# A change to a kernel

A Trainium2 kernel in raw Bass. Each change is traced through the code before it is run; then its result is given, and at the end why.

## The inputs

From the reference program:

~~~python
D_MODEL = 1024
BATCH = 1
SEQ = 256
DEPTH = 2
N_MIXERS = 2
N_HGRN_LAYERS = (DEPTH + 1) // 2
N_DSA_LAYERS = DEPTH // 2
HGRN_EXPAND = 128
HGRN_HEADS = D_MODEL // HGRN_EXPAND
HGRN_DK = HGRN_EXPAND
HGRN_DV = D_MODEL // HGRN_HEADS
HGRN_CHUNK = 32
ATT_HEADS = 16
ATT_HEAD_DIM = D_MODEL // ATT_HEADS
ATT_KV_HEADS = 2
ATT_GROUP = ATT_HEADS // ATT_KV_HEADS
IDX_HEADS = 8
IDX_HEAD_DIM = 64
TOPK_MAX = 256
Q_BLOCK = 128
DSA_SPLITS = (ATT_HEADS * ATT_HEAD_DIM, ATT_KV_HEADS * ATT_HEAD_DIM, ATT_KV_HEADS * ATT_HEAD_DIM,
              IDX_HEADS * IDX_HEAD_DIM, IDX_HEAD_DIM, IDX_HEADS)
DSA_IN_WIDTH = sum(DSA_SPLITS)
REL_BUCKETS = 32
REL_MAX_DIST = 128
D_FF = 2816
CONV_WIDTH = 3
EPS = 1e-6
NEG_BIG = -1e30
TINY = 1e-30
N_EVEN = (DEPTH + 1) // 2
N_ODD = DEPTH // 2
N_NORMS = 6
D_FF_2 = ((8 * D_MODEL // 3 + 127) // 128) * 128
FFN_RES = 0.5
SB_HEADS = 8
SB_HEAD_DIM = 64
SB_WIDTH = SB_HEADS * SB_HEAD_DIM
SB_BLOCK = 128
CONV_CH = D_MODEL // 2
def setup_inputs(seed=0):
    out = dict(first_inputs(seed))
    for name, value in second_inputs(seed + 1).items():
        if name != "x":
            out[name + "_2"] = value
    return out
def setup_inputs(seed=0):
    import zlib
    import numpy as np
    out = dict(_drawn_inputs(seed))
    spreads = {}
    factors = {'gla_b_gate_2': 8.0}
    for name, (base, spread) in spreads.items():
        noise = np.random.default_rng([zlib.crc32(name.encode()), seed]).standard_normal(out[name].shape)
        drawn = base * np.exp(spread * noise) if base else spread * noise
        out[name] = __import__('jax').numpy.asarray(drawn.astype(out[name].dtype))
    for name, factor in factors.items():
        out[name] = (out[name] * factor).astype(out[name].dtype)
    return out
~~~

## The kernel

This version passes the check below. Parts that the changes do not touch are left out, as marked.

~~~python
from contextlib import ExitStack
import math
import numpy as np
import concourse.bass as bass
from concourse import mybir
F32 = mybir.dt.float32
F32R = mybir.dt.float32r
BF16 = mybir.dt.bfloat16
U8 = mybir.dt.uint8
ALU = mybir.AluOpType
ACT = mybir.ActivationFunctionType
AX_X = mybir.AxisListType.X
P = 128
D = 1024
SEQ = 256
NTB = SEQ // P
NK = D // P
FF = 2816
SLAB = 256
NF = FF // SLAB
RING = 4
# ... lines 22 to 24 left out
TINY = 1e-30
LN_EDGE = 2.0 ** -60
HG_HEADS = 8
GLA_HEADS = 4
# ... lines 29 to 34 left out
GLA_TAU = 16.0
SOFTPLUS_EDGE = 20.0
CONV_CHUNKS = 4
# ... lines 38 to 44 stand in the diff
AT_BANKS = [0, 1, 6]
IDENT, CAUSAL, STRICT, TRI, ONES, ONEHOT, ZEROS = 0, 128, 256, 384, 512, 640, 1024
CONST_COLS = ZEROS + 512
# ... lines 48 to 68 left out
class Tally:
    def __init__(self):
        self.n = {}
    def __call__(self, sem, more=1):
        self.n[sem] = self.n.get(sem, 0) + more
        return self.n[sem]
class Uses:
    def __init__(self):
        self.uses = [0] * RING
        self.dmas = [0] * RING
    def take(self, slot, dmas=1):
        u = self.uses[slot]
        self.uses[slot] += 1
        self.dmas[slot] += 16 * dmas
        return u, self.dmas[slot]
    def skip(self, slot, n):
        self.uses[slot] += n
        self.dmas[slot] += 16 * n
def build(nc, A, out):
    with ExitStack() as ctx:
        def sb(name, shape, dt=F32):
            return ctx.enter_context(nc.sbuf_tensor(name, shape, dt))
        def sem(name):
            return ctx.enter_context(nc.semaphore(name))
        raw = [sb(f"raw{s}", [P, 2048]) for s in range(RING)]
        w_hi = [sb(f"w_hi{s}", [P, 2048], F32R) for s in range(RING)]
        w_lo = [sb(f"w_lo{s}", [P, 2048], F32R) for s in range(RING)]
# ... lines 96 to 98 left out
        xn = sb("xn", [P, NTB, D])
# ... lines 100 to 102 left out
        level_mask = sb("level_mask", [P, len(LEVELS), P], U8)
# ... lines 104 to 107 left out
        ps = ctx.enter_context(nc.psum_tensor("ps", [P, 8, 512], F32))
        bias_dram = nc.dram_tensor("bias_rows", (ATT_HEADS, P, DISTS), F32, kind="Internal").ap()
        ident = const[:, IDENT:IDENT + P]
        zeros = const[:, ZEROS:ZEROS + 512]
# ... lines 112 to 120 left out
        one_minus_lb = small[:, 80:88]
# ... lines 122 to 128 left out
        def words(a, n):
            return arena[:, a:a + n]
        proj = words(0, 16 * 512).rearrange("p (s n) -> p s n", n=512)
# ... lines 132 to 138 left out
        for name, src in [
            ("attn_norm", A["attn_norm"].rearrange("l (c p) -> (l c) p", p=P)),
            ("ffn_norm", A["ffn_norm"].rearrange("l (c p) -> (l c) p", p=P)),
            ("hgrn_gate_norm", A["hgrn_gate_norm"]),
            ("hgrn_lower_bounds", A["hgrn_lower_bounds"].rearrange("l (c p) -> (l c) p", p=P)),
            ("norm_g_2", A["norm_g_2"].rearrange("l g (c p) -> (l g c) p", p=P)),
# ... lines 145 to 152 left out
        ]:
            row_of[name] = n_rows
            done, n = 0, src.shape[0]
            while done < n:
                k = min(n - done, P - n_rows % P)
                row_src.append((n_rows % P, n_rows // P, k, src[done:done + k, :]))
                done += k
# ... lines 160 to 166 stand in the diff
        w_gate = words(14336, 512)
        def col(name, i=0):
            c = row_of[name] + i
            return cols[:, c:c + 1]
        raw_full = [sem(f"raw_full{s}") for s in range(RING)]
        hi_done = [sem(f"hi_done{s}") for s in range(RING)]
        slab_ready = [sem(f"slab_ready{s}") for s in range(RING)]
        slab_used = [sem(f"slab_used{s}") for s in range(RING)]
        x_in = [sem(f"x_in{tb}") for tb in range(NTB)]
        zeros_set, first_in, rows_in, tables_in = sem("zeros_set"), sem("first_in"), sem("rows_in"), sem("tables_in")
# ... lines 177 to 183 left out
        proj_free = [sem(f"proj_free{s}") for s in range(RING)]
        up_half = sem("up_half")
        half_done = sem("half_done")
        conv_in = [sem(f"conv_in{b}") for b in range(2)]
        tap_done = [sem(f"tap_done{b}") for b in range(2)]
        conv_done = [sem(f"conv_done{b}") for b in range(2)]
        silu_done = [sem(f"silu_done{b}") for b in range(2)]
        gt_done = [sem(f"gt_done{b}") for b in range(2)]
        gt_hi = [sem(f"gt_hi{b}") for b in range(2)]
# ... lines 193 to 204 stand in the diff
        sb_z, sb_min, sb_ln, sb_sp, sb_rest, sb_w, sb_pv = (
            sem("sb_z"), sem("sb_min"), sem("sb_ln"), sem("sb_sp"), sem("sb_rest"), sem("sb_w"), sem("sb_pv"))
        cv_tap, cv_turn, cv_ms, cv_std, cv_norm, cv_back, cv_silu = (
            sem("cv_tap"), sem("cv_turn"), sem("cv_ms"), sem("cv_std"), sem("cv_norm"), sem("cv_back"), sem("cv_silu"))
        stored = sem("stored")
        block = ctx.enter_context(nc.Block())
        def col_slab(w, c0, n=SLAB):
            return w[:, bass.ds(c0, n)].rearrange("(c p) n -> p c n", p=P)
        def row_slab(w, r0):
            return w[bass.ds(r0, SLAB), :].rearrange("(c p) n -> p c n", p=P)
        def raw_cols(s, a=0, n=SLAB):
            return raw[s][:, :].rearrange("p (c n) -> p c n", c=NK)[:, :, a:a + n]
# ... lines 217 to 222 left out
        hgrn_in, hgrn_out = A["hgrn_w_in"][0], A["hgrn_w_out"][0]
        dsa_in, dsa_out = A["dsa_w_in"][0], A["dsa_w_out"][0]
        hyb_in, hyb_out = A["hyb_w_in_2"][0], A["hyb_w_out_2"][0]
        gla_in, gla_out = A["gla_w_in_2"][0], A["gla_w_out_2"][0]
        DSA_K, DSA_V, DSA_QI, DSA_KI, DSA_W = 1024, 1152, 1280, 1792, 1856
# ... lines 228 to 241 stand in the diff
                q=words(0, 2048).rearrange("p (c t) -> p c t", t=SEQ), k=words(2048, 512).rearrange("p (c t) -> p c t", t=SEQ),
                qi=words(2560, 1024).rearrange("p (c t) -> p c t", t=SEQ), ki=words(3584, SEQ),
                v=words(3584 + SEQ, SEQ).rearrange("p (b n) -> p b n", b=NTB), w=words(4096, 16),
# ... lines 245 to 248 left out
                mask=words(6144, 512).rearrange("p (b s) -> p b s", b=2),
                a=words(6656, 1536).rearrange("p (b s) -> p b s", b=6), pt=words(15360, 1024).rearrange("p (b s) -> p b s", b=4))
        def hyb_views():
            return dict(
                q=words(0, 1024).rearrange("p (c t) -> p c t", t=SEQ), k_all=words(1024, 1024),
                k=words(1024, 1024).rearrange("p (c t) -> p c t", t=SEQ),
                gate=words(3072, 1024).rearrange("p (s c t) -> p s c t", s=2, t=SEQ),
# ... lines 256 to 259 left out
        def halves(t, m):
            v = t.rearrange("p (n two m) -> p n two m", two=2, m=m)
            return v[:, :, 0, :], v[:, :, 1, :]
# ... lines 263 to 266 left out
        def _(sp):
            ring = Uses()
            def load(slot, pieces):
                u, _ = ring.take(slot, len(pieces))
                sp.wait_ge(slab_ready[slot], u + 1)
                for dst, src in pieces:
                    sp.dma_start(dst, src).then_inc(raw_full[slot], 16)
            def load_four_columns(w, c0, n):
                with sp.Fori(0, n) as i:
                    for s in range(RING):
                        sp.wait_ge(slab_ready[s], i + (ring.uses[s] + 1))
                        sp.dma_start(raw_cols(s), col_slab(w, i * (RING * SLAB) + (c0 + s * SLAB))).then_inc(raw_full[s], 16)
                for s in range(RING):
                    ring.skip(s, n)
# ... lines 281 to 283 left out
            def load_ffn(f):
# ... lines 285 to 287 left out
                with sp.Fori(0, NF - 1) as i:
                    sp.wait_ge(slab_ready[0], i + (ring.uses[0] + 1))
                    sp.dma_start(raw_cols(0), col_slab(up, i * SLAB + SLAB)).then_inc(raw_full[0], 16)
                    sp.wait_ge(slab_ready[1], i + (ring.uses[1] + 1))
                    sp.dma_start(raw_cols(1), col_slab(up, i * SLAB + (FF + SLAB))).then_inc(raw_full[1], 16)
                    sp.wait_ge(slab_ready[2], i + (ring.uses[2] + 1))
                    sp.dma_start(raw_rows(2), row_slab(down, i * SLAB)).then_inc(raw_full[2], 16)
                for s in range(3):
                    ring.skip(s, NF - 1)
                load(3, [(raw_rows(3), row_slab(down, (NF - 1) * SLAB))])
# ... lines 298 to 310 stand in the diff
            load(0, [(raw_cols(0, 0, 64), ki), (raw_cols(0, 64, 64), ki), (raw_cols(0, P, P), col_slab(dsa_in, DSA_V, P))])
            load(1, [(raw_cols(1), col_slab(dsa_in, DSA_QI))])
            load(2, [(raw_cols(2), col_slab(dsa_in, DSA_QI + SLAB))])
# ... lines 314 to 337 left out
        def _(pool):
            ring = Uses()
# ... lines 340 to 343 left out
            def low_one(slot):
                u, _ = ring.take(slot)
                low(slot, u)
            def low_four(n):
                with pool.Fori(0, n) as i:
                    for s in range(RING):
                        low(s, i + ring.uses[s])
                for s in range(RING):
                    ring.skip(s, n)
            def low_ffn():
                low_one(0)
                low_one(1)
                with pool.Fori(0, NF - 1) as i:
                    low(2, i + ring.uses[2])
                for s in range(3):
# ... lines 359 to 372 stand in the diff
            pool.wait_ge(bias_in, 16)
            dsa = dsa_views()
            for tb in range(NTB):
# ... lines 376 to 378 left out
                for g in range(0, ATT_HEADS, 4):
                    S = (tb + 1) * P
                    dst = bias_x[:, g:g + 4, :] if tb else dsa["bias_0"][:, g:g + 4, :]
                    pool.tensor_tensor(dst, bias_x[:, g:g + 4, SEQ - S:SEQ],
                                       dsa["mask"][:, tb, 0:S].unsqueeze(1).broadcast_to([P, 4, S]), ALU.add).then_inc(at_bias, 1)
# ... lines 384 to 388 left out
            low_one(0)
            low_one(1)
            low_four(1)
# ... lines 392 to 398 stand in the diff
            ring, want = Uses(), Tally()
            products_done = 4
            made = [0] * RING
            def link(ins):
                ins.then_inc(act_step, 1)
                act.wait_ge(act_step, want(act_step))
            def high(slot, u, full):
                act.wait_ge(raw_full[slot], full)
                act.wait_ge(slab_used[slot], u + 1)
                act.activation(w_hi[slot][:, :], raw[slot][:, :], ACT.Copy).then_inc(hi_done[slot], 1)
            def high_one(slot, dmas=1):
                high(slot, *ring.take(slot, dmas))
            def high_four(n):
                with act.Fori(0, n) as i:
                    for s in range(RING):
                        high(s, i + ring.uses[s], i * 16 + (ring.dmas[s] + 16))
                for s in range(RING):
                    ring.skip(s, n)
            def all_copied():
                for s in range(RING):
                    act.wait_ge(proj_free[s], made[s] + 1)
            def evacuate(s, dst, scale=1.0, func=ACT.Copy):
                act.wait_ge(slab_used[s], ring.uses[s] + 1)
                ins = act.activation(dst, ps[:, 4 + s, :], func, scale=scale).then_inc(proj_free[s], 1)
                made[s] += 1
                return ins
# ... lines 425 to 438 left out
            def split_turned(gains):
                for c in range(NK):
                    if c % 2 == 0:
                        act.wait_ge(turned, want(turned))
                    act.activation(x_hi[:, c, :], ps[:, 4 + c // 2, c % 2 * SEQ:c % 2 * SEQ + SEQ], ACT.Copy,
                                   scale=gains[c]).then_inc(x_hi_done, 1)
# ... lines 445 to 461 left out
            def ffn(conv, f_conv, f):
# ... lines 463 to 485 left out
                def split(b, i, last):
# ... lines 487 to 489 left out
                    dst = x_hi if last else g_hi
# ... lines 491 to 515 left out
            p0, t, k, src = row_src[0]
            act.dma_start(rows[p0:p0 + k, t, :], src).then_inc(first_in, 16)
# ... lines 518 to 523 left out
            high_one(0)
            act.wait_ge(cols_ready, 1)
# ... lines 526 to 546 stand in the diff
                    act.activation(la["sq"][tb], ps[:, 2 * tb:2 * tb + 2, :].rearrange("p b n -> p (b n)"), ACT.Square)\
                        .then_inc(la_sq, 1)
# ... lines 549 to 558 stand in the diff
            act.wait_ge(bias_vec_done, 1)
            link(act.activation(bias_vec[0:ATT_HEADS, :], ps[0:ATT_HEADS, 2, 0:DISTS], ACT.Copy, scale=-1.0))
            act.dma_start(bias_dram, bias_vec[0:ATT_HEADS, :].unsqueeze(1).broadcast_to([ATT_HEADS, P, DISTS]))\
                .then_inc(bias_out, 16)
# ... lines 563 to 579 stand in the diff
            norm("ffn_norm", 0, 1)
            ffn(True, 0, 0)
# ... lines 582 to 609 left out
            def exps(n):
                S = (n // ATT_HEADS + 1) * P
# ... lines 612 to 633 left out
            for l in range(2):
# ... lines 635 to 698 left out
                else:
# ... lines 700 to 707 left out
                    ins.then_inc(gate_x, 1)
                    act.wait_ge(gate_x, 1)
# ... lines 710 to 717 stand in the diff
                rms_product()
                updates += 1
# ... lines 720 to 723 left out
                if l == 0:
                    high_one(0)
                    high_one(1)
                rms_product()
# ... lines 728 to 734 stand in the diff
            def link(ins):
                ins.then_inc(dve_step, 1)
                dve.wait_ge(dve_step, want(dve_step))
            def flat(bank, n=1):
                return ps[:, bank:bank + n, :].rearrange("p b n -> p (b n)")
            def copy_product(s, at, parts=(P, 512), scale=1.0):
                used[s] += 1
                made[s] += 1
                dve.wait_ge(slab_used[s], used[s] + 1)
                dst, src = arena[0:parts[0], at:at + parts[1]], ps[0:parts[0], 4 + s, 0:parts[1]]
                dve.tensor_scalar(dst, src, scale, None, ALU.mult).then_inc(proj_free[s], 1)
# ... lines 746 to 748 left out
            def copy_four(n, at):
                with dve.Fori(0, n) as i:
                    for s in range(RING):
                        dve.wait_ge(slab_used[s], i + (used[s] + 2))
                        dve.tensor_copy(arena[:, bass.ds(i * 2048 + (at + s * 512), 512)], ps[:, 4 + s, :]).then_inc(proj_free[s], 1)
                for s in range(RING):
                    used[s] += n
                    made[s] += n
# ... lines 757 to 794 left out
            def add_normed_product(half):
                dve.wait_ge(gain_in, want(gain_in, 16))
                for tb in range(NTB):
                    product_done(tb)
                    mean_square(tb)
                    dve.tensor_tensor(xn[:, tb, 0:512], flat(2 * tb), gain_row[:, 0:512], ALU.mult).then_inc(y_gained, 1)
                    r = inverse_root(tb, half)
                    dve.tensor_tensor(xn[:, tb, 512:1024], flat(2 * tb + 1), gain_row[:, 512:1024], ALU.mult).then_inc(y_gained, 1)
                    dve.wait_ge(y_gained, want(y_gained, 2))
                    dve.scalar_tensor_tensor(h[:, tb, :], xn[:, tb, :], r, h[:, tb, :], ALU.mult, ALU.add).then_inc(h_ready, 1)
# ... lines 805 to 810 stand in the diff
                    def low(slot):
                        dve.wait_ge(hi_done[slot], i + (used[slot] + 2))
                        dve.tensor_tensor(w_lo[slot][:, :], raw[slot][:, :], w_hi[slot][:, :].bitcast(F32), ALU.subtract)\
                            .then_inc(slab_ready[slot], 1)
                    if not last:
                        low(0)
                    if conv:
                        for b in range(2):
                            bank = ps[:, 4 + 2 * odd + b, :]
                            def tap(g, k):
                                shift = 2 - k
                                c = i * 2 + (row_of["ffn_conv_w"] + f_conv * 132 + k * 44 + g * 22 + b)
                                dst = ff_c[:, b, g, shift:SEQ]
# ... lines 824 to 847 left out
                body(NF - 1, 0, True)
                used[0] += NF
                used[1] += NF
# ... lines 851 to 910 stand in the diff
                    dve.wait_ge(la_sq, want(la_sq))
                    link(dve.tensor_reduce(head_ssq[:, a:z], la["sq"][tb].rearrange("p (h d) -> p h d", d=dv), AX_X, ALU.add))
                    dve.tensor_scalar(head_ms[:, a:z], head_ssq[:, a:z], 1.0 / dv, EPS, ALU.mult, ALU.add).then_inc(la_ms, 1)
# ... lines 914 to 930 left out
            for s in range(RING):
                dve.sem_inc(slab_ready[s], 1)
                dve.sem_inc(slab_used[s], 1)
                dve.sem_inc(proj_free[s], 1)
            for b in range(2):
                dve.sem_inc(gt_done[b], 1)
# ... lines 937 to 945 stand in the diff
            lb_col = cols[:, row_of["hgrn_lower_bounds"]:row_of["hgrn_lower_bounds"] + NK]
            dve.tensor_tensor(lb_a, lb_col, lb_col, ALU.subtract).then_inc(lb_step, 1)
            dve.wait_ge(lb_step, 2)
            link(dve.reciprocal(lb_a, lb_b))
# ... lines 950 to 972 stand in the diff
            ffn(True, 0, 0)
            add_product(norm_block)
# ... lines 975 to 985 left out
            for tb in range(NTB):
                S = (tb + 1) * P
                score = dsa["score"][:, tb, 0:S]
                for hd in range(IDX_HEADS):
                    w = dsa["w_scaled"][:, tb * IDX_HEADS + hd:tb * IDX_HEADS + hd + 1]
                    bank, at = (2 * (1 + hd // 4) + hd % 2, hd // 2 % 2) if tb else (hd % 2, hd // 2)
# ... lines 992 to 999 left out
            for tb in range(NTB):
                S = (tb + 1) * P
# ... lines 1002 to 1004 left out
                rest, src = dsa["rest"][:, 0:S], score
                for _ in range(TOP_K // 8):
                    link(dve.max(top8, src))
                    link(dve.match_replace(rest, top8, src, TAKEN))
                    src = rest
                mask = dsa["mask"][:, tb, 0:S]
# ... lines 1011 to 1014 left out
            def logits(n):
                tb, hd = divmod(n, ATT_HEADS)
                S = (tb + 1) * P
                slot = n % 6
# ... lines 1019 to 1025 left out
            def copy_turned(n):
                S = (n // ATT_HEADS + 1) * P
# ... lines 1028 to 1059 left out
            for l in range(2):
# ... lines 1061 to 1064 left out
                if l == 0:
# ... lines 1066 to 1085 left out
                    def convolve(n):
                        for _ in range(n):
# ... lines 1088 to 1090 left out
                            src, dst, w = hyb["pad"][:, c, k:k + SEQ], hyb["co"][:, c, :], col("conv_dw_w_2", k * 4 + c)
# ... lines 1092 to 1129 left out
                    for tb in range(NTB):
                        dve.tensor_scalar(xn[:, tb, 0:512], ps[:, 6 + tb, :], ln_mv[:, 2 * tb:2 * tb + 1], ln_rstd[:, tb:tb + 1],
                                          ALU.subtract, ALU.mult).then_inc(cv_norm, 1)
# ... lines 1133 to 1137 left out
                else:
                    la = gla_views()
# ... lines 1140 to 1157 stand in the diff
                norm("norm_g_2", l * 6 + 4)
                ffn(False, 0, 3 + 2 * l)
                add_normed_product(True)
        @block.tensor
        def _(pe):
            used, made, want = [0] * RING, [0] * RING, Tally()
# ... lines 1164 to 1187 left out
            def token_slab(s):
                return tokens(s, 4 + s, 0, SLAB, 0)
            def project_four(how, n, fresh=None):
                with pe.Fori(0, n) as i:
                    for s in range(RING):
                        pe.wait_ge(slab_ready[s], i + (used[s] + 2))
                        pe.wait_ge(proj_free[s], i + (made[s] + 1))
                        (how(s) if s or fresh is None else how(s, fresh)).then_inc(slab_used[s], 1)
                for s in range(RING):
                    used[s] += n
                    made[s] += n
# ... lines 1199 to 1206 left out
            def half_token_slab(s, tb):
                if tb == 0:
                    begin(s)
                ins = tokens(s, 4 + s, 0, SLAB, 0, [tb])
                if tb == NTB - 1:
                    ins.then_inc(slab_used[s], 1)
            def all_copied():
                for s in range(RING):
                    pe.wait_ge(proj_free[s], made[s] + 1)
# ... lines 1216 to 1251 left out
            def ffn(f):
# ... lines 1253 to 1266 left out
                def down(s, u, i, last):
# ... lines 1268 to 1277 left out
                    ins.then_inc(slab_used[s], 1)
                up(0, 0, True)
                with pe.Fori(0, NF // 2) as j:
                    for odd in range(2):
                        up(j * 2 + (odd + 1), 1 - odd)
                        i = j * 2 + odd
                        down(2, i + used[2], i, False)
                down(3, used[3], NF - 1, True)
                used[0] += NF
# ... lines 1287 to 1310 stand in the diff
                        o = ps[:, 2 * tb + c // 512, c % 512:c % 512 + dv]
                        n = 2 * hd + tb
                        if within:
                            ins = pe.matmul(o, la["scores"][:, n * P:n * P + P], v_of(la, tb, hd, dv),
                                            start=c % 512 == 0, stop=tb == 0,
                                            skip_group_check=True)
                        else:
# ... lines 1318 to 1331 stand in the diff
                pe.wait_ge(proj_free[3], made[3] + 1)
                keep_warm(WARM_HEADS)
# ... lines 1334 to 1346 left out
            turn_rows(n_rows)
            pe.wait_ge(tables_in, 3 * 16)
# ... lines 1349 to 1359 stand in the diff
            turn()
            ffn(0)
# ... lines 1362 to 1372 left out
            def index_dots(pair):
                tb = min(pair, 1)
                S = (tb + 1) * P
                per = 512 // S
# ... lines 1377 to 1386 left out
            copied = list(made)
# ... lines 1388 to 1399 left out
            def queries_keys(n):
                tb, hd = divmod(n, ATT_HEADS)
                S = (tb + 1) * P
# ... lines 1403 to 1443 left out
            for l in range(2):
# ... lines 1445 to 1449 left out
                if l == 0:
# ... lines 1451 to 1511 left out
                    for c in range(4):
                        for tb in range(NTB):
                            at = c % 2 * SEQ + tb * P
# ... lines 1515 to 1518 left out
                else:
                    la = gla_views()
                    pe.wait_ge(slab_ready[2], used[2] + 2)
                    features(2, 0, 0, GATE_RANK, 0, x_new()).then_inc(slab_used[2], 1)
# ... lines 1523 to 1526 left out
                    for c in range(4):
                        ins = pe.matmul(ps[:, 1 + c // 2, c % 2 * SEQ:c % 2 * SEQ + SEQ], w_gate[0:GATE_RANK, c * P:c * P + P],
                                        la["rank"], start=True, stop=True, skip_group_check=True)
                    ins.then_inc(gate_mm, 1)
# ... lines 1531 to 1541 stand in the diff
                keep_warm(WARM_NORMED)
                turn()
# ... lines 1544 to 1549 left out
def kernel(**inputs):
# ... lines 1551 to 1557 left out
    A = {name: nc.dram_tensor("in_" + name, a.shape, mybir.dt.from_np(a.dtype), kind="ExternalInput").ap()
# ... lines 1559 to 1563 left out
~~~

## The check

Each version is built for the chip and then run in the instruction-level simulator with its race detector on. The run must end, and the outputs must be finite and agree with the reference within bounds. A version can fail by a data race, a semaphore race, a deadlock, NaN or inf, wrong values, a read of memory that it has not written, or a refusal by the build. The simulator fills memory that was never written with NaN and refuses most reads of bytes that still belong to an earlier tile. The race detector takes semaphore waits and drains, with what follows from them, as order. Queue order serves between TensorE's matmuls and transposes, except in the row-tile case below; on another engine it does not order a compute instruction's write after an earlier compute instruction's read, whatever the distance. It also counts as data races, when nothing orders them, two engines on one PSUM bank and 32-partition quadrant, reads included; two matmuls from different row tiles of one tiling mode into one bank and quadrant; and two Pool instructions in which different Q7 cores both read or both write the same 16 partitions, the cores being counted from each operand's start partition. A wait on an engine's compute instruction covers its earlier compute instructions. Most reads of SBUF or PSUM bytes last written under another tensor's name are refused, padding included.

## Change 1, to the kernel above

~~~diff
--- before.py
+++ after.py
@@ -38,7 +38,7 @@
 TAPS_AHEAD, TAPS_BETWEEN = 64, 8
 BUCKETS = 32
 MAX_DIST = 128
-LEVELS = [64, 32, 16, 8, 4, 2, 1]
+LEVELS = [1, 2, 4, 8, 16, 32, 64]
 DISTS = 3 * P
 WARM_STEP, WARM_HEADS = 4, 3
 WARM, WARM_NORMED = 12, 18
@@ -160,7 +160,7 @@
                 n_rows += k
         n_row_tiles = -(-n_rows // P)
         n_first = row_src[0][2]
-        rows = words(8192, n_row_tiles * P).rearrange("p (t n) -> p t n", n=P)
+        rows = words(12288, n_row_tiles * P).rearrange("p (t n) -> p t n", n=P)
         masks_in = words(10240, len(LEVELS) * P).rearrange("p (l n) -> p l n", n=P)
         rel_bias_sb = words(15360, ATT_HEADS)
         bias_vec = words(15488, DISTS)
@@ -193,12 +193,11 @@
         g_ready = sem("g_ready")
         dve_step = sem("dve_step")
         act_step = sem("act_step")
-        la_gate, la_ln_in, la_ln, la_k = sem("la_gate"), sem("la_ln_in"), sem("la_ln"), sem("la_k")
-        la_diff, la_exp, la_factors, la_scores = sem("la_diff"), sem("la_exp"), sem("la_factors"), sem("la_scores")
+        la_k, la_decay, la_factors, la_scores = sem("la_k"), sem("la_decay"), sem("la_factors"), sem("la_scores")
         la_masked, la_cross = sem("la_masked"), sem("la_cross")
         la_out, la_sq, la_ms, la_std, la_silu = sem("la_out"), sem("la_sq"), sem("la_ms"), sem("la_std"), sem("la_silu")
-        la_q = sem("la_q")
         gate_rank, gate_mm, gate_x, gate_ln = sem("gate_rank"), sem("gate_mm"), sem("gate_x"), sem("gate_ln")
+        gate_log, gate_decay = sem("gate_log"), sem("gate_decay")
         ix_dots, ix_relu, ix_acc = sem("ix_dots"), sem("ix_relu"), sem("ix_acc")
         at_mask, at_bias, at_qk, at_max, at_exp, at_tr, at_pt, at_pv = (
             sem("at_mask"), sem("at_bias"), sem("at_qk"), sem("at_max"), sem("at_exp"), sem("at_tr"), sem("at_pt"), sem("at_pv"))
@@ -228,14 +227,13 @@
         def hgrn_views():
             return dict(
                 q=words(0, 2048), f=words(2048, 2048), v=proj[:, 8:12, :], gate=words(6144, 2048),
-                k=words(8192, 2048), b=words(10240, 2048), qt=words(12288, 2048), ln2=words(12288, 2048),
-                kt=xn[:, :, :].rearrange("p b n -> p (b n)"), scores=words(14336, 2048),
-                e=words(2048, 2048), cross=words(2048, 1024), sq=[words(10240, 1024), words(11264, 1024)])
+                k=words(8192, 2048), decay=words(10240, 2048), qt=words(12288, 2048), scores=words(14336, 2048),
+                cross=words(2048, 1024), sq=[words(10240, 1024), words(11264, 1024)])
         def gla_views():
             return dict(
                 q=words(0, 1024), k=words(1024, 1024), v=proj[:, 4:8, :], gate=words(4096, 2048),
-                x=words(6656, 1024), f=words(6656, 1024), b=words(8704, 1024), e=words(9728, 1024),
-                qt=words(10752, 1024), kt=xn[:, 0, :], scores=words(12800, 1024), cross=words(13824, 512),
+                x=words(6656, 1024), f=words(6656, 1024), decay=words(8704, 1024), e=words(9728, 1024),
+                qt=words(10752, 1024), scores=words(12800, 1024), cross=words(13824, 512),
                 sq=[words(6656, 1024), words(7680, 1024)], rank=proj[0:GATE_RANK, 12, 0:SEQ])
         def dsa_views():
             return dict(
@@ -298,13 +296,14 @@
             for tb in range(NTB):
                 sp.dma_start(h[:, tb, :], A["x"][0, tb * P:tb * P + P, :]).then_inc(x_in[tb], 16)
             for s in range(RING):
-                load(s, [(raw_cols(s), col_slab(hgrn_in, s * SLAB))])
+                load(s, [(raw_cols(s), col_slab(hgrn_in, D + s * SLAB))])
             for p0, t, k, src in row_src[1:]:
                 sp.dma_start(rows[p0:p0 + k, t, :], src).then_inc(rows_in, 16)
             sp.dma_start(const[:, CAUSAL:ZEROS], A["shape_const"][:, CAUSAL:ZEROS]).then_inc(tables_in, 16)
             sp.dma_start(masks_in, A["level_masks"]).then_inc(tables_in, 16)
             sp.dma_start(rel_bias_sb[0:BUCKETS, :], A["rel_bias"]).then_inc(tables_in, 16)
-            load_four_columns(hgrn_in, RING * SLAB, 3)
+            load_four_columns(hgrn_in, 0, 1)
+            load_four_columns(hgrn_in, 2 * D, 2)
             load_out(hgrn_out)
             load_ffn(0)
             ki = dsa_in[:, DSA_KI:DSA_KI + 64].rearrange("(c p) n -> p c n", p=P)
@@ -359,14 +358,12 @@
                     ring.skip(s, NF - 1)
                 low_one(3)
             pool.memset(zeros, 0.0).then_inc(zeros_set, 1)
-            pool.memset(xn[:, :, :], 0.0)
-            low_four(3)
-            pool.wait_ge(la_gate, 1)
-            for hd in range(HG_HEADS):
-                k = hgrn_views()["k"][:, hd * SEQ:hd * SEQ + SEQ]
-                ins = pool.tensor_scalar(k, k, one_minus_lb[:, hd:hd + 1], None, ALU.mult)
-            ins.then_inc(la_k, 1)
-            low_four(2)
+            ring.skip(0, 1)
+            for s in range(1, RING):
+                low_one(s)
+            low_four(1)
+            for s in range(RING):
+                ring.skip(s, 3)
             low_ffn()
             low_four(2)
             low_one(0)
@@ -392,7 +389,9 @@
             low_ffn()
             low_ffn()
             low_one(2)
-            low_four(4)
+            low_four(1)
+            for s in range(RING):
+                ring.skip(s, 3)
             low_ffn()
         @block.scalar
         def _(act):
@@ -526,21 +525,13 @@
             split_turned([col("attn_norm", c) for c in range(NK)])
             for s in range(1, RING):
                 high_one(s)
-            def linear_attention(H, slabs, last):
-                for n, m in enumerate(LEVELS + [P]):
-                    for half in halves(la["e"], m):
-                        act.wait_ge(la_diff, want(la_diff))
-                        act.activation(half, half, ACT.Exp).then_inc(la_exp, 1)
-                    if n in slabs:
-                        s, dst = slabs[n]
-                        evacuate(s, dst)
-                        high_one(s)
-                n = SLAB * 2 * (RING - len(last))
-                for s in range(RING - len(last)):
-                    act.wait_ge(proj_free[s], made[s] + 1)
-                act.activation(la["gate"][:, 0:n], la["gate"][:, 0:n], ACT.Silu)
-                for s in last:
+            def linear_attention(H):
+                for s in range(RING):
+                    evacuate(s, la["v"][:, s, :])
+                    high_one(s)
+                for s in range(RING):
                     evacuate(s, la["gate"][:, s * 512:s * 512 + 512], func=ACT.Silu)
+                    high_one(s)
                 preload_sqrt().then_inc(la_silu, 1)
                 for tb in range(NTB):
                     act.wait_ge(la_out, want(la_out))
@@ -549,10 +540,13 @@
                     act.wait_ge(la_ms, want(la_ms))
                     at = tb * H
                     act.activation(head_std[:, at:at + H], head_ms[:, at:at + H], ACT.Sqrt).then_inc(la_std, 1)
-                for s in last:
-                    high_one(s)
             la = hgrn_views()
-            high_four(1)
+            for s in range(RING):
+                high_one(s)
+                act.wait_ge(slab_used[s], ring.uses[s])
+                at = slice(s * 512, s * 512 + 512)
+                act.activation(la["k"][:, at], ps[:, 4 + s, :], ACT.Sigmoid, scale=-1.0)
+                act.activation(la["f"][:, at], ps[:, 4 + s, :], ACT.Sigmoid).then_inc(proj_free[s], 1)
             columns(n_first, n_rows, 2)
             act.wait_ge(lb_step, 1)
             act.activation(lb_b, lb_a, ACT.Exp).then_inc(lb_step, 1)
@@ -563,17 +557,7 @@
             high_four(1)
             for s in range(RING):
                 made[s] += 2
-            all_copied()
-            act.activation(la["k"], la["f"], ACT.Sigmoid, scale=-1.0)
-            act.activation(la["f"], la["f"], ACT.Sigmoid).then_inc(la_gate, 1)
-            for s in range(RING):
-                evacuate(s, proj[:, 8 + s, :])
-                high_one(s)
-                if s == 0:
-                    act.wait_ge(la_ln_in, 1)
-                    act.activation(la["f"], la["f"], ACT.Ln)
-                    act.activation(la["ln2"], la["ln2"], ACT.Ln, scale=1.0 / LN_EDGE).then_inc(la_ln, 1)
-            linear_attention(HG_HEADS, {2 * s + 2: (s, proj[:, 12 + s, :]) for s in range(3)}, [3])
+            linear_attention(HG_HEADS)
             split_turned([col("hgrn_gate_norm")] * NK)
             high_one(0)
             high_one(1)
@@ -710,8 +694,12 @@
                     link(act.activation(la["e"], la["x"], ACT.Abs))
                     link(act.activation(la["e"], la["e"], ACT.Exp, scale=-1.0))
                     act.activation(la["e"], la["e"], ACT.Ln, bias=1.0).then_inc(gate_ln, 1)
-                    high_four(1)
-                    linear_attention(GLA_HEADS, {j + 1: (j % RING, proj[:, 4 + j, :]) for j in range(6)}, [2, 3])
+                    high_one(0)
+                    act.wait_ge(gate_log, 1)
+                    act.activation(la["f"], la["x"], ACT.Exp, scale=1.0 / GLA_TAU).then_inc(gate_decay, 1)
+                    for s in range(1, RING):
+                        high_one(s)
+                    linear_attention(GLA_HEADS)
                     split_turned([col("gla_norm_g_2", c % 2) for c in range(NK)])
                 high_one(0)
                 high_one(1)
@@ -728,7 +716,7 @@
                 updates += 1
         @block.vector
         def _(dve):
-            used, made, want = [0] * RING, [0] * RING, Tally()
+            used, made, want, lows = [0] * RING, [0] * RING, Tally(), Uses()
             def all_copied():
                 for s in range(RING):
                     dve.wait_ge(proj_free[s], made[s] + 1)
@@ -805,6 +793,15 @@
             def out_used():
                 for s in range(RING):
                     used[s] += 1
+            def low_one(slot):
+                u, _ = lows.take(slot)
+                dve.wait_ge(hi_done[slot], u + 1)
+                dve.tensor_tensor(w_lo[slot][:, :], raw[slot][:, :], w_hi[slot][:, :].bitcast(F32), ALU.subtract)\
+                    .then_inc(slab_ready[slot], 1)
+            def lows_elsewhere(n):
+                for s in range(RING):
+                    lows.skip(s, n[s])
+            FFN_USES = [NF, NF, NF - 1, 1]
             def ffn(conv, f_conv, f):
                 q0 = f * NF
                 def body(i, odd, last):
@@ -851,60 +848,68 @@
                 used[2] += NF - 1
                 used[3] += 1
             def linear_attention(la, H, dv, gains):
-                q, k, qt, kt, b, e = la["q"], la["k"], la["qt"], la["kt"], la["b"], la["e"]
+                q, k, qt, f = la["q"], la["k"], la["qt"], la["f"]
                 scores = la["scores"]
-                banks = H // 2
-                def differences(n):
-                    m = levels[n]
-                    b_lo, b_up = halves(b, m)
-                    e_lo, e_up = halves(e, m)
-                    r = b_lo[:, :, m - 1:m].broadcast_to([P, H * SEQ // (2 * m), m])
-                    if n:
-                        dve.wait_ge(la_factors, want(la_factors, 2))
-                    for dst, x, y in ((e_lo, r, b_lo), (e_up, b_up, r)):
-                        dve.tensor_tensor(dst, x, y, ALU.subtract).then_inc(la_diff, 1)
+                W = H // 2 * SEQ
+                base = want(la_factors, 0)
+                def group(t, g):
+                    return t[:, g * W:g * W + W]
+                def decay(n, g):
+                    if n == 0:
+                        return group(f, g)
+                    at = sum(H * SEQ >> j for j in range(1, n)) + g * (W >> n)
+                    return la["decay"][:, at:at + (W >> n)]
                 def by_head(t, bank):
                     return t[:, bank * 512:bank * 512 + 512].rearrange("p (n t) -> p n t", t=P)
-                for hd in range(H):
-                    a = hd * SEQ
-                    ins = dve.tensor_tensor_scan(b[:, a:a + SEQ], la["f"][:, a:a + SEQ], zeros[:, 0:SEQ], 0.0, ALU.add, ALU.add)
-                link(ins)
-                levels = LEVELS + [P]
-                differences(0)
-                for n in range(banks):
+                def masked(n, g):
+                    m = LEVELS[n]
+                    mask = level_mask[:, n, :].rearrange("p (n two m) -> p n two m", two=2, m=m)[:, :, 1, :]
+                    mask = mask.unsqueeze(1).broadcast_to([P, H, P // (2 * m), m])
+                    at = scores[:, g * H * P:(g + 1) * H * P]\
+                        .rearrange("p (b n two m) -> p b n two m", b=H, two=2, m=m)[:, :, :, 1, :]
+                    src = ps[:, 2 * (n % 2) + g, 0:H * 64].rearrange("p (b n m) -> p b n m", b=H, m=m)
                     dve.wait_ge(la_scores, want(la_scores))
-                    ins = dve.tensor_tensor(by_head(scores, n), by_head(flat(n), 0),
-                                            ident.unsqueeze(1).broadcast_to([P, 4, P]), ALU.mult)
-                ins.then_inc(la_masked, 1)
-                def masked(n):
-                    m = levels[n]
-                    mask = level_mask[:, n, :].rearrange("p (n two m) -> p n two m", two=2, m=m)[:, :, 1, :]
-                    mask = mask.unsqueeze(1).broadcast_to([P, 8, P // (2 * m), m])
-                    dve.wait_ge(la_masked, want(la_masked))
-                    for bank in range(H // 4):
-                        dve.wait_ge(la_scores, want(la_scores))
-                        at = scores[:, bank * 1024:bank * 1024 + 1024]\
-                            .rearrange("p (b n two m) -> p b n two m", b=8, two=2, m=m)[:, :, :, 1, :]
-                        src = flat(2 * (n % 2) + bank).rearrange("p (b n m) -> p b n m", b=8, m=m)
-                        ins = dve.copy_predicated(at, mask, src)
-                    ins.then_inc(la_masked, 1)
-                for n, m in enumerate(levels):
-                    if 1 <= n < len(LEVELS):
-                        dve.wait_ge(la_scores, want(la_scores, 0) + H // 4)
-                    for t, x, part in ((kt, k, 0), (qt, q, 1)):
-                        dve.wait_ge(la_exp, want(la_exp))
-                        dve.tensor_tensor(halves(t, m)[part], halves(x, m)[part], halves(e, m)[part], ALU.mult)\
-                            .then_inc(la_factors, 1)
-                    if n < len(LEVELS):
-                        differences(n + 1)
-                        if n:
-                            masked(n - 1)
-                    if n == len(LEVELS) - 1:
-                        masked(n)
-                want(la_masked)
-                dve.wait_ge(la_factors, want(la_factors, 2))
+                    dve.copy_predicated(at, mask, src).then_inc(la_masked, 1)
+                def next_level(n, g):
+                    m = LEVELS[n]
+                    dve.wait_ge(la_factors, base + 2 * n + g + 1)
+                    if n:
+                        dve.wait_ge(la_decay, want(la_decay))
+                    pair = decay(n, g).rearrange("p (n two) -> p n two", two=2)
+                    lower, upper = pair[:, :, 0], pair[:, :, 1]
+                    if n < len(LEVELS) - 1:
+                        k_lo, q_up = halves(group(k, g), m)[0], halves(group(qt, g), m)[1]
+                        to = [P, W // (2 * m), m]
+                        by_lo, by_up = lower.unsqueeze(2).broadcast_to(to), upper.unsqueeze(2).broadcast_to(to)
+                    else:
+                        def block(t, tb, half):
+                            return group(t, g).rearrange("p (h b two m) -> p h b two m", b=NTB, two=2, m=m)[:, :, tb, half, :]
+                        def of_block(d, tb):
+                            return d.rearrange("p (h b) -> p h b", b=NTB)[:, :, tb].unsqueeze(2).broadcast_to([P, H // 2, m])
+                        k_lo, q_up = block(k, 0, 0), block(qt, 1, 1)
+                        by_lo, by_up = of_block(lower, 1), of_block(upper, 0)
+                    dve.tensor_tensor(q_up, q_up, by_lo, ALU.mult)
+                    dve.tensor_tensor(k_lo, k_lo, by_up, ALU.mult).then_inc(la_factors, 1)
+                    if n < len(LEVELS) - 1:
+                        dve.tensor_tensor(decay(n + 1, g), lower, upper, ALU.mult).then_inc(la_decay, 1)
+                for g in range(2):
+                    dve.tensor_tensor(group(qt, g), group(q, g), group(f, g), ALU.mult).then_inc(la_factors, 1)
+                low_one(3)
+                for n in range(H // 2):
+                    dve.wait_ge(la_scores, want(la_scores))
+                    dve.tensor_tensor(by_head(scores, n), by_head(flat(n), 0),
+                                      ident.unsqueeze(1).broadcast_to([P, 4, P]), ALU.mult).then_inc(la_masked, 1)
+                dve.wait_ge(la_masked, want(la_masked, H // 2))
+                for n in range(len(LEVELS)):
+                    for g in range(2):
+                        masked(n, g)
+                        next_level(n, g)
+                    low_one(n % RING)
+                want(la_factors, 2 + 2 * len(LEVELS))
+                want(la_masked, 2 * len(LEVELS))
                 dve.wait_ge(la_scores, want(la_scores, H // 4))
                 dve.tensor_copy(la["cross"][:, 0:H * P], flat(4, H // 4)).then_inc(la_cross, 1)
+                low_one(3)
                 gate = la["gate"].rearrange("p (s n) -> p s n", n=512)
                 for tb in range(NTB):
                     a, z = tb * H, tb * H + H
@@ -937,9 +942,10 @@
             dve.wait_ge(first_in, 2 * 16)
             for tb in range(NTB):
                 norm_block(tb)
+            low_one(0)
             dve.wait_ge(cols_ready, 1)
             split_normed("attn_norm", 0)
-            copy_four(1, 0)
+            lows_elsewhere([1, 2, 2, 2])
             dve.wait_ge(tables_in, 3 * 16)
             dve.wait_ge(cols_ready, 2)
             link(dve.tensor_copy(level_mask[:, :, :], masks_in))
@@ -950,23 +956,39 @@
             link(dve.tensor_tensor(lb_b, lb_b, lb_a, ALU.mult))
             link(dve.tensor_tensor(lb, lb_b, lb_b, ALU.subtract))
             link(dve.tensor_scalar(one_minus_lb, lb, -1.0, 1.0, ALU.mult, ALU.add))
-            copy_four(1, 2048)
+            la = hgrn_views()
             for s in range(RING):
-                used[s] += 2
-                made[s] += 2
-            la = hgrn_views()
-            dve.wait_ge(la_gate, 1)
+                used[s] += 1
+                made[s] += 1
+            all_copied()
             for hd in range(HG_HEADS):
                 f = la["f"][:, hd * SEQ:hd * SEQ + SEQ]
                 ins = dve.tensor_scalar(f, f, one_minus_lb[:, hd:hd + 1], lb[:, hd:hd + 1], ALU.mult, ALU.add)
             link(ins)
-            dve.tensor_scalar(la["ln2"], la["f"], TINY, LN_EDGE, ALU.max, ALU.min)
-            dve.tensor_scalar(la["f"], la["f"], LN_EDGE, None, ALU.max).then_inc(la_ln_in, 1)
-            dve.wait_ge(la_ln, 1)
-            dve.tensor_tensor(la["f"], la["f"], la["ln2"], ALU.add).then_inc(la_q, 1)
-            dve.wait_ge(la_q, 1)
+            link(dve.tensor_scalar(la["f"], la["f"], TINY, None, ALU.max))
+            for hd in range(HG_HEADS):
+                k = la["k"][:, hd * SEQ:hd * SEQ + SEQ]
+                ins = dve.tensor_scalar(k, k, one_minus_lb[:, hd:hd + 1], None, ALU.mult)
+            ins.then_inc(la_k, 1)
+            for s in range(RING):
+                copy_product(s, s * 512)
+                if s < RING - 1:
+                    low_one(s)
+            all_copied()
+            dve.wait_ge(la_k, 1)
+            for s in range(RING):
+                used[s] += 2
+                made[s] += 2
             dve.wait_ge(bias_out, 16)
             linear_attention(la, HG_HEADS, P, [col("hgrn_gate_norm")] * NK)
+            lows_elsewhere(FFN_USES)
+            lows_elsewhere([4, 3, 3, 3])
+            lows_elsewhere(FFN_USES)
+            lows_elsewhere(FFN_USES)
+            lows_elsewhere([4, 4, 3, 3])
+            lows_elsewhere(FFN_USES)
+            lows_elsewhere(FFN_USES)
+            lows_elsewhere([1, 1, 2, 1])
             out_used()
             add_product(norm_block)
             split_normed("ffn_norm", 0)
@@ -1140,18 +1162,20 @@
                     used[2] += 1
                     dve.wait_ge(slab_used[2], used[2] + 1)
                     dve.tensor_copy(la["rank"], ps[0:GATE_RANK, 0, 0:SEQ]).then_inc(gate_rank, 1)
-                    for s in range(2):
-                        copy_product(s, s * 512, scale=P ** -0.5)
+                    copy_product(0, 0, scale=P ** -0.5)
+                    low_one(0)
+                    copy_product(1, 512, scale=P ** -0.5)
                     dve.wait_ge(gate_ln, 1)
-                    link(dve.scalar_tensor_tensor(la["x"], la["x"], 0.0, la["e"], ALU.min, ALU.subtract))
-                    link(dve.tensor_scalar(la["x"], la["x"], 1.0 / GLA_TAU, None, ALU.mult))
-                    for s in range(2, RING):
-                        copy_product(s, s * 512)
+                    dve.scalar_tensor_tensor(la["x"], la["x"], 0.0, la["e"], ALU.min, ALU.subtract).then_inc(gate_log, 1)
+                    low_one(1)
+                    copy_product(2, 2 * 512)
+                    low_one(2)
+                    copy_product(3, 3 * 512)
                     all_copied()
+                    dve.wait_ge(gate_decay, 1)
                     for s in range(RING):
                         used[s] += 2
                         made[s] += 2
-                    dve.sem_inc(la_q, 1)
                     linear_attention(la, GLA_HEADS, SLAB, [col("gla_norm_g_2", c % 2) for c in range(NK)])
                 out_used()
                 add_normed_product(False)
@@ -1287,24 +1311,34 @@
                 used[1] += NF
                 used[2] += NF - 1
                 used[3] += 1
-            def linear_attention(la, H, dv, between):
-                def scores(per, n, bank, k, q):
-                    out_ap = ps[:, bank + n // per, n % per * (512 // per):(n % per + 1) * (512 // per)]
-                    if len(q.shape) == 3:
-                        out_ap = out_ap.rearrange("p (n m) -> p n m", m=q.shape[2])
-                    ins = pe.matmul(out_ap, k, q, start=True, stop=True, skip_group_check=True)
-                    if n % per == per - 1:
+            def linear_attention(la, H, dv):
+                copied = list(made)
+                rest = [(s, tb) for s in (0, 1, 2, 3) * 2 for tb in range(NTB)]
+                def between():
+                    half_token_slab(*rest.pop(0))
+                def full_scores(n, bank, k, q):
+                    ins = pe.matmul(ps[:, bank + n // 4, n % 4 * P:n % 4 * P + P], k, q, start=True, stop=True, skip_group_check=True)
+                    if n % 4 == 3:
                         ins.then_inc(la_scores, 1)
-                masked = want(la_masked, 0)
+                between()
+                between()
+                for s in range(RING):
+                    pe.wait_ge(proj_free[s], copied[s] + 1)
+                pe.wait_ge(la_k, 1)
                 for n in range(2 * H):
-                    scores(4, n, 0, la["k"][:, n * P:n * P + P], la["q"][:, n * P:n * P + P])
+                    full_scores(n, 0, la["k"][:, n * P:n * P + P], la["q"][:, n * P:n * P + P])
+                factors, masked = want(la_factors, 0), want(la_masked, 0)
                 for n, m in enumerate(LEVELS):
-                    between(n)
-                    pe.wait_ge(la_factors, want(la_factors, 2))
-                    pe.wait_ge(la_masked, masked + max(n, 1))
-                    for i in range(2 * H):
-                        scores(8, i, 2 * (n % 2), la["kt"][:, i * P:i * P + P], halves(la["qt"][:, i * P:i * P + P], m)[1])
-                between(len(LEVELS))
+                    for g in range(2):
+                        between()
+                        pe.wait_ge(la_factors, factors + 2 * n + g + 1)
+                        pe.wait_ge(la_masked, masked + H // 2 + max(2 * (n - 2) + g + 1, 0))
+                        for i in range(H):
+                            at = (g * H + i) * P
+                            q_up = halves(la["qt"][:, at:at + P], m)[1]
+                            ins = pe.matmul(ps[:, 2 * (n % 2) + g, i * 64:i * 64 + 64].rearrange("p (n m) -> p n m", m=m),
+                                            la["k"][:, at:at + P], q_up, start=True, stop=True, skip_group_check=True)
+                        ins.then_inc(la_scores, 1)
                 def outputs(tb, within):
                     for hd in range(H):
                         c = hd * dv
@@ -1318,14 +1352,14 @@
                             ins = pe.matmul(o, la["cross"][:, hd * P:hd * P + P], v_of(la, 0, hd, dv), start=False, stop=True,
                                             skip_group_check=True)
                     return ins
-                pe.wait_ge(la_masked, want(la_masked, 1 + len(LEVELS)))
+                pe.wait_ge(la_masked, want(la_masked, H // 2 + 2 * len(LEVELS)))
                 outputs(0, True).then_inc(la_out, 1)
                 for s in range(H // 4):
                     pe.wait_ge(proj_free[s], made[s] + 1)
-                pe.wait_ge(la_factors, want(la_factors, 2))
+                pe.wait_ge(la_factors, want(la_factors, 2 + 2 * len(LEVELS)))
                 for hd in range(H):
                     a = hd * SEQ
-                    scores(4, hd, 4, la["kt"][:, a:a + P], la["qt"][:, a + P:a + SEQ])
+                    full_scores(hd, 4, la["k"][:, a:a + P], la["qt"][:, a + P:a + SEQ])
                 outputs(1, True)
                 pe.wait_ge(la_cross, want(la_cross))
                 outputs(1, False).then_inc(la_out, 1)
@@ -1349,11 +1383,8 @@
             pe.matmul(ps[0:ATT_HEADS, 2, 0:DISTS], rel_bias_sb[0:BUCKETS, :], const[0:BUCKETS, ONEHOT:ONEHOT + DISTS],
                       start=True, stop=True).then_inc(bias_vec_done, 1)
             project_four(feature_slab, 1)
-            project_four(token_slab, 1)
             la = hgrn_views()
-            pe.wait_ge(la_q, 1)
-            pe.wait_ge(la_k, 1)
-            linear_attention(la, HG_HEADS, P, lambda n: half_token_slab(n // 2, n % 2))
+            linear_attention(la, HG_HEADS, P)
             turn(xn)
             project_out(x_new())
             keep_warm(WARM)
@@ -1531,11 +1562,7 @@
                     for s in range(1, RING):
                         project(feature_slab, s)
                     pe.wait_ge(gate_x, 1)
-                    pe.wait_ge(la_q, 2)
-                    def values_and_gates(n):
-                        for tb in range(NTB):
-                            half_token_slab(n % RING, tb)
-                    linear_attention(la, GLA_HEADS, SLAB, values_and_gates)
+                    linear_attention(la, GLA_HEADS, SLAB)
                     turn(xn)
                     fresh = x_new()
                 project_out(fresh if l else None)
~~~

### Trace

1. Inventory, in diff order.
- `LEVELS` reversed to 1..64.
- `rows` moves from word 8192 to 12288.
- Semaphores `la_gate`, `la_ln_in`, `la_ln`, `la_diff`, `la_exp`, `la_q` go; `la_decay`, `gate_log`, `gate_decay` arrive.
- Views lose `b`, `kt`, `ln2` (and `e` in HGRN) and gain `decay`.
- SP loads the f slabs first, then q, then v and gate.
- Pool drops the `xn` memset and the k scaling, and does fewer lows.
- ACT evacuates f and k straight from banks 4..7, then v and gates in `linear_attention`.
- DVE takes over lows through `lows`, and builds decay products level by level.
- PE works per group g, in banks 2*(n%2)+g, with `between()` popping 16 half slabs.
- GLA gets the `gate_log`/`gate_decay` handshake.

2. Arena placement. HGRN: q 0..2048, f 2048..4096, v 4096..6144, gate 6144..8192, k 8192..10240, decay 10240..12288, qt 12288..14336, scores 14336..16384. ACT now writes k early, and `rows` has left 8192, so loading `rows` cannot meet that write. `masks_in` is 7*128 = 896 words from 10240, beside k. DVE writes qt over `rows` only after `dve.wait_ge(cols_ready, 2)`, and decay over `masks_in` only after the linked copy into `level_mask`. `bias_vec` at 15488 lies under scores, and `bias_out` is still waited for first.

3. Ring counts, HGRN. Five uses per slot: f, q, v, gate, out. Pool: skip slot 0, `low_one(1..3)` at u=0, `low_four(1)` at u=1, skip 3, giving 5. DVE: `low_one(0)` at u=0, skip [1,2,2,2] leaves 2 everywhere, slots 0..2 at u=2, `low_one(3)` at u=2, then n%4 for seven levels gives slots 0..3 at u=3 and 0..2 at u=4, and the last `low_one(3)` is u=4. Every slot reaches 5. Does Pool and DVE incrementing one `slab_ready` race? Each later low waits on `hi_done`, whose high waits on `raw_full`, whose load waits on the earlier `slab_ready`. The increments form a chain.

4. Later skips. `FFN_USES` is 11, 11, 10, 1. The FFN order is 0, DSA, 1, 2, hybrid, 3, 4, GLA, matching the calls. DSA 13 slabs as [4,3,3,3]; hybrid is 10 input plus 4 output slabs as [4,4,3,3]; before the GLA values come rank in slot 2 and q,k, so [1,1,2,1]. Some of the Pool lines for these are left out, but slab totals agree.

5. `proj_free` for HGRN. Initial 1; ACT's f makes 2; DVE's `copy_product` needs `slab_used` >= 3 and makes 3; ACT's v makes 4 and gate 5. DVE's `all_copied()` with made=1 waits for 2, covering both sigmoids, since k's activation precedes f's on ACT. PE has made=2 when `copied` is taken, and its waits for 3 cover q. ACT `evacuate` for v has `ring.uses`=3, waiting `slab_used` >= 4, which is the third use. For gate it is 5. Counts fit.

6. Could PE overwrite bank 2 with diagonal scores before ACT reads the bias vector there, now that `la_gate` is gone? The first `between()` needs slot 0's v slab ready; that low waits for `hi_done[0]` at u=2, which ACT issues in the `high_four(1)` after the linked bank 2 read. The chain orders it, with `begin`'s body left out.

7. Deadlock over `between`. PE pops v0 twice before scores, then v1, v2, v3 in levels 0..2 and gates 0..3 in levels 3..6: 2+14 = 16. Gate 0 at level 3 needs DVE's low at the end of level 0, which needs ACT's copy of v0, already projected. Gate 3 at level 6 needs the low after level 3; v3 finished in level 2. DVE's out-slab low on slot 0 at level 4 needs gate 0, projected in level 3. No cycle.

8. Factors. DVE's two qt products give +1, +2; `next_level(n,g)` gives +2n+g+3. PE waits for 2n+g+1: level 0 g 0 wants 1, level 1 g 0 wants 3, level 6 g 1 wants 14. The cross product wants 16. DVE itself waits for `base + 2 * n + g + 1` before rereading qt and k. `la_decay`: 12 increments, 12 waits, n=1,g=0 wanting the first. May DVE overwrite k,qt of a group while PE reads? `masked(n, g)` waits for that group's `la_scores` first.

9. PSUM. Diagonals fill banks 0..3 (H=8) or 0..1 (H=4), H/2 increments. Level 0 and 1 wait for all H/2 masks. Level 2 g 0 adds 1 = `masked(0,0)`, level 3 g 1 adds 4 = `masked(1,1)`. Final wait H/2+14 matches. Columns are disjoint 64-wide pieces with `start=True`; nothing accumulates across them, and the Trainium skill states a start clears bits, not data. Cross scores use banks 4 (and 5) after `proj_free` shows the gates evacuated.

10. Writes into `scores` by successive `copy_predicated`: `masked(1,0)` waits for scores whose matmuls waited for `la_factors` of `next_level(0,0)`, issued after `masked(0,0)`. Ordered, not by queue alone.

11. ACT's `sq` against decay. `sq[0]` is 10240..11264, written after the first `la_out`, which may precede `next_level(6,1)`. Level 6 decay sits at offset 1984..2016, word 12224 on, inside `sq[1]`. That half waits for the second `la_out`, behind the `la_factors` 16 wait. `sq[0]` overlaps only decay 1, read in level 1. The overlap is harmless.

12. Values. At m=1, qt=q*f gives f_t between s=t-1 and t. Next, upper queries take the lower block's product, lower keys the upper block's: right for m=2, and for m=64 inductively. The last step uses `of_block(lower, 1)` for queries of block 1 and `of_block(upper, 0)` for keys of block 0, giving the cross decay. Factors are at most 1, so no overflow; the identity multiply writes all of scores. Both kt's and qt's unwritten halves are gone, so the dropped memset has no reader here. The masks' host builder is left out; `masks_in` is indexed by `LEVELS` position.

13. GLA. ACT writes e, `gate_ln`; DVE forms min(x,0)-e, `gate_log`; ACT exponentiates by 1/16 in place, `gate_decay`; DVE waits before qt. `low_one(1)` needs ACT's high after that exponential, already signalled. Decay needs under 1024 words at 8704, below e at 9728. PE's missing `la_q` is replaced by `proj_free` on all four slots.

14. Shapes. `halves` on [P,1024] with m up to 32 gives 3-D operands; broadcasts are step 0 sources; every SBUF operand starts at partition 0. `copy_predicated` stays partition plus three dims.

15. Nothing found fails. The riskiest access is the in-place rewriting of k and qt while PE is reading; `dve.wait_ge(la_scores, want(la_scores))` closes it. Residual risk sits in left-out lines (mask builder, `begin`, the tail). The forecast is a pass.

Verdict before the run: it passes the check (chance of passing: 82 in 100).

### Result

The version passed the check. It also gave the right result on a Trainium2 chip.

## Why change 1 passed

A near version failed with a data race:

~~~text
RaceCondition: Single-core race (core 0)
READ(raw0) without proper synchronization with prior op WRITE(raw0) that updates raw_full0 to 1200, but this READ only waited on raw_full0 >= 1184. The prior op is SDMA packets on HWDGE queue of SP (qSPDynamicHW) engines 0,1,2,3,4,5,6,7,8,9,10,11,12,13,14,15 (#243 on engine 0).
[cut]
~~~

From that version to this one:

~~~diff
--- before.py
+++ after.py
@@ -983,5 +983,5 @@
             linear_attention(la, HG_HEADS, P, [col("hgrn_gate_norm")] * NK)
             lows_elsewhere(FFN_USES)
-            lows_elsewhere([3, 3, 3, 3])
+            lows_elsewhere([4, 3, 3, 3])
             lows_elsewhere(FFN_USES)
             lows_elsewhere(FFN_USES)
~~~

The change moves twelve GLA residual slabs from Pool to DVE: three calls in the GLA branch and nine in `linear_attention`. `low_one` knows which slab it is on only through the hand-kept count `lows`: `u, _ = lows.take(slot)` then `dve.wait_ge(hi_done[slot], u + 1)`. It has no wait on `raw_full`. It learns that `raw` has landed only through ACT's `high`, which waits for `raw_full` before it increments `hi_done`.

DVE has no such lows between the HGRN and GLA calls, so `lows_elsewhere` must add every slab in between. `lows_elsewhere([4, 3, 3, 3])` stands for the DSA layer. With 3 for slot 0, every later slot 0 wait asks for one `hi_done` too few. ACT's previous high can meet it, and that one proves only the previous load.

The near run says this: a read of `raw0` behind a DMA that takes `raw_full0` to 1200, with only 1184 waited for, exactly one 16-count load less. The reader is not named. It is likely a GLA `low_one(0)`, the only DVE users of the changed count. The rule comes from the code's wait chain and the message; the Trainium skill's DMA page adds that only the full count means the data has landed. The extra slot 0 use restores the match.

The trace in hindsight. The forecast was right. Step 4 decided it: it compared the skips between the two attention calls with the slabs, and step 3 gave the chain from `hi_done` to `raw_full`. Recounted: five uses per slot in HGRN, 14 `la_factors` before the last level and 16 before the cross scores, 12 `la_decay`, level 6 decay at word 12224. Step 4 took DSA's "13 slabs as [4,3,3,3]" with its Pool lines partly left out; the near run now supports slot 0's 4. Step 15 named the rewriting of `k` and `qt` as riskiest, not the skip counts. The pass settles, for this run, the mask builder and `begin`, which steps 12 and 6 left open.

To carry over. When an engine takes over part of a ring's slabs and keeps its own use count, recount per slot every slab handled elsewhere between its calls, because a count one too small waits for the previous load and reads a buffer whose new data may not have landed.
